# A change to a kernel

A Trainium2 kernel in raw Bass. Each change is traced through the code before it is run; then its result is given, and at the end why.

## The inputs

From the reference program:

~~~python
D_MODEL = 1024
BATCH = 1
SEQ = 256
DEPTH = 1
HEAD_DIM = 64
N_HEADS_TOTAL = D_MODEL // HEAD_DIM
N_HEADS_MOBA = N_HEADS_TOTAL // 2
N_HEADS_SWA = N_HEADS_TOTAL - N_HEADS_MOBA
N_KV_SWA = 2
GQA_GROUP = N_HEADS_SWA // N_KV_SWA
MIX_WIDTH = N_HEADS_TOTAL * HEAD_DIM
MOBA_BLOCK = 256
MOBA_TOPK = 3
MOBA_QCHUNK = 16
SWA_WINDOW = 128
N_BUCKETS = 32
MAX_DISTANCE = 128
D_FF = 4 * D_MODEL
EPS = 1e-6
W_A = N_HEADS_MOBA * HEAD_DIM
W_QB = N_HEADS_SWA * HEAD_DIM
W_KVB = N_KV_SWA * HEAD_DIM
D_IN = 3 * W_A + W_QB + 2 * W_KVB
MLSTM_HEADS = 4
MLSTM_DH = 128
MLSTM_W = MLSTM_HEADS * MLSTM_DH
MLSTM_CHUNK = 128
CONV_W = 5
N_MGATES = 4 * MLSTM_HEADS
DIFF_HEADS = 4
DIFF_DH = 64
DIFF_DV = 2 * DIFF_DH
DIFF_QK_W = DIFF_HEADS * 2 * DIFF_DH
DIFF_W = DIFF_HEADS * DIFF_DV
Q_BLOCK = 128
OFF_MQ = 0
OFF_MK = OFF_MQ + MLSTM_W
OFF_MV = OFF_MK + MLSTM_W
OFF_MO = OFF_MV + MLSTM_W
OFF_MG = OFF_MO + MLSTM_W
OFF_DQ = OFF_MG + N_MGATES
OFF_DK = OFF_DQ + DIFF_QK_W
N_BRANCH = 2
def setup_inputs(seed=0):
    out = dict(first_inputs(seed))
    for name, value in second_inputs(seed + 1).items():
        if name != "x":
            out[name + "_2"] = value
    return out
def setup_inputs(seed=0):
    import zlib
    import numpy as np
    out = dict(_drawn_inputs(seed))
    spreads = {}
    factors = {'sinks': 6.57,
     'b1': 4.704,
     'b2': 8.0,
     'norm_mix_g_2': 6.773,
     'conv_b_2': 8.0,
     'mlstm_norm_g_2': 8.0,
     'diff_lam_2': 5.033,
     'diff_norm_g_2': 8.0,
     'norm_ffn_g_2': 8.0,
     'norm_f_g_2': 5.704}
    for name, (base, spread) in spreads.items():
        noise = np.random.default_rng([zlib.crc32(name.encode()), seed]).standard_normal(out[name].shape)
        drawn = base * np.exp(spread * noise) if base else spread * noise
        out[name] = __import__('jax').numpy.asarray(drawn.astype(out[name].dtype))
    for name, factor in factors.items():
        out[name] = (out[name] * factor).astype(out[name].dtype)
    return out
~~~

## The kernel

This version passes the check below. Parts that the changes do not touch are left out, as marked.

~~~python
from contextlib import ExitStack
import math
import numpy as np
import concourse.bass as bass
from concourse import mybir
ALU = mybir.AluOpType
ACT = mybir.ActivationFunctionType
AX_X = mybir.AxisListType.X
F32 = mybir.dt.float32
BF16 = mybir.dt.bfloat16
F32R = mybir.dt.float32r
P = 128
S = 256
D = 1024
NT = S // P
KD = D // P
HD = 64
# ... lines 18 to 23 left out
EXPERTS = 16
CAP = 32
# ... lines 26 to 35 left out
PRELUDE = N_ADA0 + N_WIN + N_ADA12 + N_WOUT + N_W1 + N_W2 + N_MIX2 + N_GATES2 + N_UP + N_WOUT2
UNIT = 4 * SLOT
# ... lines 38 to 41 left out
GROUP = 4
# ... lines 43 to 63 left out
C_SLOTROW = C_IDENT + P
# ... lines 65 to 71 left out
B_CONVW, B_CONVB, B_NMIX, B_NFFN, B_MLN, B_DNG, B_ROWS = 0, 40, 48, 56, 64, 68, 69
# ... lines 73 to 86 left out
    half = BUCKETS // 2
# ... lines 88 to 93 left out
def build_program(nc, A, out, bias_scratch):
    with ExitStack() as ctx:
        def sb(name, shape, dt=F32):
            return ctx.enter_context(nc.sbuf_tensor(name, shape, dt))
        def sems(text):
            return [ctx.enter_context(nc.semaphore(n)) for n in text.split()]
# ... lines 100 to 102 left out
        ARENA = 16896
        arena = sb("arena", [P, ARENA])
        arena_at = nc.sbuf_base - 4 * ARENA
# ... lines 106 to 112 left out
        slotrow = const[:, C_SLOTROW:C_SLOTROW + CAP]
# ... lines 114 to 118 left out
        xres = sb("xres", [P, NT, D])
        xres_at = nc.sbuf_base - 4 * NT * D
        hT = sb("hT", [P, KD, S])
        hT_at = nc.sbuf_base - 4 * KD * S
        ybuf = sb("ybuf", [P, NT, D])
        work = sb("work", [P, NT, D])
        cols = sb("cols", [P, A_ROWS + B_ROWS])
        colA = cols[:, 0:A_ROWS]
        colB = cols[:, A_ROWS:A_ROWS + B_ROWS]
        ones = sb("ones", [P, P])
        stats = sb("stats", [P, 7, 6])
# ... lines 130 to 134 left out
        crep_at = nc.sbuf_base - 4 * 2 * 256
# ... lines 136 to 143 left out
        router = sb("router", [P, KD, EXPERTS])
# ... lines 145 to 169 left out
        att_logits = hT[:, :, :].rearrange("p k s -> p (k s)")[:, 0:1536].rearrange("p (b h n) -> p b h n", b=2, h=2)
        probs = work[:, :, :].rearrange("p t d -> p (t d)")[:, 0:1536].rearrange("p (b h n) -> p b h n", b=2, h=2)
# ... lines 172 to 185 left out
        mv = view(16768, 16, 2)
        bn6 = view(16800, 16, 6)
        wg = view(9760, KD, 100)
        mixin = ybuf
        hA = nc.alloc_sbuf_tensor_at("hA", [P, 2, MH, S], F32R, offset=hT_at)
        mixT = mixin[:, :, :].rearrange("p t d -> p (t d)").rearrange("p (k s) -> p k s", k=KD)
# ... lines 192 to 200 stand in the diff
        taken = top_rows[0:EXPERTS, 2, :]
        router_s = mgate[:, :, :].rearrange("p k n -> p (k n)")
        aff = router_s[:, 0:32].rearrange("p (t e) -> p t e", t=NT)
        rankc = router_s[:, 32:64].rearrange("p (t e) -> p t e", t=NT)
        best8 = router_s[0:EXPERTS, 64:96].rearrange("p (n m) -> p n m", n=4)
        aff_s = router_s[:, 96:104]
# ... lines 207 to 210 left out
        sixth = [ahead[:, c * D:(c + 1) * D] for c in range(4)] + [ahead_y[:, 0:D], ahead_y[:, D:2 * D], ahead_x, ahead_c]
        expert_rows = nc.alloc_sbuf_tensor_at("expert_rows", [P, 4, 512], F32, offset=xres_at)
        silu, hid, ye = expert_rows[:, 0, :], expert_rows[:, 1, :], expert_rows[:, 3, :]
        hidT = expert_rows[:, 2, :].rearrange("p (c j t) -> p c j t", c=4, j=4)
        PS = ctx.enter_context(nc.psum_tensor("PS", [P, 8, 512], F32))
# ... lines 216 to 221 left out
        (slots_used, ident_in, consts_in, c_in, x_in, rows_in, rows_in_pool, late_in, mg_in, ones_set, cols_turned, cols_set, bias_rows, bias_row_set,
# ... lines 223 to 246 left out
        (logit16, negmax16, exp16, aff_set, aff_rows, best_set, left_set, taken_set, rank_set, rank_cols, sel_set, sel_rest_set,
         weighted_set, seeded, gathered, xe_out) = sems(
# ... lines 249 to 252 left out
        ahead_loaded, ahead_x_loaded, ahead_c_loaded, fourth_factor, fourth_normed, wout2_first, final_set, out_stored = sems("ahead_loaded ahead_x_loaded ahead_c_loaded fourth_factor fourth_normed wout2_first final_set out_stored")
        squared, root_set = sems("squared root_set")
        N1, POST1, N2, POST2, N3, N4, NLAST = range(7)
# ... lines 256 to 259 left out
        normed, turned = sems("normed turned")
        placed = sems("placed_dve placed_act")
        act_rounded, act_split = sems("act_rounded act_split")
        att_rounded, att_split, ff_split = sems("att_rounded att_split ff_split")
        T1, T2, T3, TBRANCH, T4 = range(5)
# ... lines 265 to 277 left out
        def round_slot(eng, g):
            n = SPLIT.index(g)
            arrived(eng, g)
            if n >= 2:
                eng.wait_ge(slots_used, used(SPLIT[n - 2]))
            for piece in pieces():
                nc.scalar.activation(halves(g, 0)[:, piece], slot(g)[:, piece], ACT.Copy).then_inc(slot_rounded, 1)
# ... lines 285 to 291 left out
        def after(g, k=2):
# ... lines 293 to 299 left out
        def halved(u):
            return u in (APART + 1, EXPERTS * UNITS_EACH - 1)
        def second_of(u):
            return 16 * sum(halved(unit_of(n)) for n in range(fill_of(u) % BUFFERS, fill_of(u) + 1, BUFFERS))
        def everywhere(row, n):
            return bass.AP(row.tensor, row.offset, [[0, P], [1, n]])
        class Chain:
            def __init__(self, eng, sem):
                self.eng, self.sem, self.n = eng, sem, 0
            def __call__(self, instruction):
                self.n += 1
                instruction.then_inc(self.sem, 1)
                self.eng.wait_ge(self.sem, self.n)
# ... lines 313 to 318 stand in the diff
        w1, w2 = by_rows(A["w1"][0]), by_rows(A["w2"][0])
        w_in2, w_out2 = by_rows(A["w_in_2"][0]), by_rows(A["w_out_2"][0])
        up_a, up_b = by_rows(A["w_up_a_2"][0]), by_rows(A["w_up_b_2"][0])
        def k8(g):
            return slot(g).rearrange("p (k n) -> p k n", k=KD)
        def k4(g):
# ... lines 325 to 339 left out
        for half in range(2):
# ... lines 341 to 360 left out
        def _(sp):
            sp.dma_start(xres[:, :, :], A["x"][0].rearrange("(t p) d -> p t d", p=P)).then_inc(x_in, 16)
            down = A["w_down_e_2"][0].rearrange("e (q p c) n -> e q p (c n)", q=2, p=P)
            gate_up = [A[n][0].rearrange("e (p h k) n -> e h p (k n)", p=P, h=2) for n in ("w_gate_e_2", "w_up_e_2")]
            for g, (dst, src) in enumerate(loads):
# ... lines 366 to 368 left out
                if g == G_GATES2 + 4:
                    sp.dma_start(ahead[:, :], down[0, 1][:, 0:4 * D]).then_inc(ahead_loaded, 16)
# ... lines 371 to 376 left out
                if g == G_WIN + 8:
                    sp.dma_start(router[:, :, :], A["w_router_2"][0].rearrange("(k p) e -> p k e", p=P)).then_inc(late_in, 16)
                    sp.dma_start(gain_rows[:, :], A["norm_ffn_g_2"][0].rearrange("(p k) -> p k", p=P)).then_inc(late_in, 16)
                    sp.dma_start(mgate[:, :, :], w_in2[:, :, GATE0:GATE0 + 16]).then_inc(mg_in, 16)
                if g == G_ADA12 + 2:
# ... lines 382 to 385 left out
                    sp.dma_start(b2bc, everywhere(A["b2"], D)).then_inc(late_in, 16)
                    sp.dma_start(G1, everywhere(A["norm_gains"][0, 1], D)).then_inc(late_in, 16)
                    sp.dma_start(G2, everywhere(A["norm_gains"][0, 3], D)).then_inc(late_in, 16)
                if g >= RING_P:
                    if g - RING_P in SPLIT:
                        split_done(sp, g - RING_P)
                    else:
                        sp.wait_ge(slots_used, used(g - RING_P))
                sp.dma_start(dst(g), src).then_inc(loaded[g % RING_P], 16)
            for u in range(1, EXPERTS * UNITS_EACH):
                e, kind, n = u // UNITS_EACH, u % UNITS_EACH, fill_of(u)
                b = n % BUFFERS
                if u == 1:
                    sp.wait_ge(mixed, 2)
                    sp.dma_start(ahead_y, down[0, 1][:, 4 * D:6 * D]).then_inc(ahead_loaded, 16)
                if u == 2:
                    split_done(sp, PRELUDE - 3)
                if u == 3:
                    sp.wait_ge(slots_used, PRELUDE)
                if u == APART:
                    sp.wait_ge(logit16, 1)
                    sp.dma_start(ahead_x, down[0, 1][:, 6 * D:7 * D]).then_inc(ahead_x_loaded, 16)
                    sp.wait_ge(rank_cols, 1)
                    sp.dma_start(ahead_c, down[0, 1][:, 7 * D:8 * D]).then_inc(ahead_c_loaded, 16)
# ... lines 410 to 416 left out
                if u == EXPERTS * UNITS_EACH - 1:
                    sp.dma_start(expert_ring[:, FILL[b], 0:4 * D], src[:, 0:4 * D]).then_inc(unit_loaded[b], 16)
                    sp.wait_ge(pairs_used, 2 * unit_of(n - BUFFERS) + 2)
                    for sem, first, last in zip(tail_loaded, (4, 6, 7), (6, 7, 8)):
                        part = slice(first * D, last * D)
                        sp.dma_start(expert_ring[:, FILL[b], part], src[:, part]).then_inc(sem, 16)
                    continue
                for half, sem in enumerate((unit_loaded[b], second_loaded[b])):
                    part = slice(half * UNIT // 2, (half + 1) * UNIT // 2)
                    if half == 1:
                        sp.wait_ge(pairs_used, 2 * unit_of(n - BUFFERS) + 2)
                    sp.dma_start(expert_ring[:, FILL[b], part], src[:, part]).then_inc(sem, 16)
            for t in range(NT):
                for half in range(2):
                    c = slice(512 * half, 512 * (half + 1))
                    sp.wait_ge(final_set, 2 * t + half + 1)
                    sp.dma_start(out[0, t * P:(t + 1) * P, c], work[:, t, c]).then_inc(out_stored, 16)
            sp.wait_ge(out_stored, 16 * 2 * NT)
        @block.tensor
        def _(pe):
            def turn(out_, in_, n=P):
                return nc.tensor.transpose(out_, in_, ident[0:n, 0:n])
# ... lines 439 to 463 left out
            def weights_still(g, bank):
                w = parts(g, KD)
                for m in range(2):
                    mm = channels_out(PS[:, bank, m * S:(m + 1) * S], w, slice(m * P, (m + 1) * P), hR, ALL_K)
                mm.then_inc(slots_used, 1)
            def keep_awake(bank, times):
                for _ in range(times):
                    nc.tensor.matmul(PS[:, bank, 0:S], ident, dist[:, 0:S], start=True, stop=True)
# ... lines 472 to 474 left out
            def raw_channels(g, bank, t):
                for m in range(2):
                    for k in range(KD):
                        mm = nc.tensor.matmul(PS[:, bank, m * S + t * P:m * S + (t + 1) * P],
                                              k8(g)[:, k, m * P:(m + 1) * P], hT[:, k, t * P:(t + 1) * P],
                                              start=(k == 0), stop=(k == KD - 1))
                return mm
            def tokens_still(g, half, bank):
                for t in range(NT):
                    mm = tokens_half(g, half, PS[:, bank + t, :], t)
                mm.then_inc(slots_used, 1)
            def turn_tile(n, src, base, t):
                pe.wait_ge(normed, 2 * n + t + 1)
# ... lines 488 to 495 stand in the diff
                        mm.then_inc(turned, 1)
            def turn_tiles(n, src, base):
                for t in range(NT):
                    turn_tile(n, src, base, t)
            def ada(g, k, bank):
                arrived(pe, g)
                for j in range(4):
                    mm = nc.tensor.matmul(PS[32 * j:32 * j + 32, bank, :], crep[:, k, :],
                                          slot(g)[:, 512 * j:512 * (j + 1)], start=(k == 0), stop=(k == 7),
                                          tile_position=(0, 32 * j))
                mm.then_inc(slots_used, 1)
            def turn_mod(r, bank):
                for q in range(4):
                    mm = turn(PS[:, bank, q * P:(q + 1) * P], modrow[:, r, q * P:(q + 1) * P])
                mm.then_inc(mod_turned, 1)
            pe.wait_ge(crep_set, 1)
            for k in range(8):
                ada(G_ADA0 + k, k, 2)
                if k == 2:
                    pe.wait_ge(ident_in, 16)
                    turn_tiles(T1, work, 4)
                if k == 5:
# ... lines 518 to 520 left out
                    turn(PS[:, 0, A_ROWS:A_ROWS + B_ROWS], rowsB[:, :], B_ROWS).then_inc(cols_turned, 1)
# ... lines 522 to 526 left out
            for t in range(NT):
                pe.wait_ge(placed[0], 2 * T1 + t + 1)
                pe.wait_ge(placed[1], 2 * T1 + t + 1)
# ... lines 530 to 532 left out
            mm.then_inc(slots_used, 1)
            pe.wait_ge(act_split, 2 * T1 + 2)
            for i in range(N_WIN):
# ... lines 536 to 550 left out
                else:
# ... lines 552 to 555 left out
                    mm.then_inc(slots_used, 1)
# ... lines 557 to 578 left out
            def turn_pair(p):
# ... lines 580 to 582 left out
                for h in range(2):
# ... lines 584 to 586 left out
                    turn(PS[:, 2 + h, S:S + P], pr[:, P:S]).then_inc(probs_turned, 1)
# ... lines 588 to 625 left out
            for i in range(2):
                wout(i, 0)
                wout(i, 1).then_inc(slots_used, 1)
# ... lines 629 to 631 left out
            wout(2, 1).then_inc(slots_used, 1)
            wout(3, 1).then_inc(slots_used, 1)
# ... lines 634 to 641 left out
            pe.wait_ge(placed[0], 2 * T2 + 1)
            pe.wait_ge(placed[1], 2 * T2 + 1)
# ... lines 644 to 646 left out
            pe.wait_ge(placed[0], 2 * T2 + 2)
            pe.wait_ge(placed[1], 2 * T2 + 2)
            raw_channels(G_MLP, 0, 1).then_inc(slots_used, 1)
# ... lines 650 to 659 left out
            for half in range(2):
# ... lines 661 to 666 left out
                for i in these:
                    if i < N_W2 - 2:
# ... lines 669 to 671 left out
                        mm.then_inc(slots_used, 1)
# ... lines 673 to 675 left out
            mlp_out(N_W2 - 2, 1, 1).then_inc(slots_used, 1)
            mlp_out(N_W2 - 1, 1, 1).then_inc(slots_used, 1)
            for t in range(NT):
# ... lines 679 to 682 left out
                pe.wait_ge(placed[0], 2 * T3 + t + 1)
                pe.wait_ge(placed[1], 2 * T3 + t + 1)
# ... lines 685 to 691 left out
            mm.then_inc(slots_used, 1)
# ... lines 693 to 767 left out
            def turn_branch(br, bank):
                for t in range(NT):
                    if br == 0:
                        pe.wait_ge(normed, 2 * TBRANCH + t + 1)
# ... lines 772 to 775 left out
                    mm.then_inc(turned, 1)
            def project(i):
# ... lines 778 to 781 left out
                mm.then_inc(slots_used, 1)
# ... lines 783 to 789 left out
            last_gates(1).then_inc(slots_used, 1)
# ... lines 791 to 802 left out
            def seed(t):
                pe.wait_ge(mixed, t + 1)
                for half in range(2):
                    mm = nc.tensor.matmul(PS[:, 4 + 2 * t + half, :], ident, xres[:, t, 512 * half:512 * (half + 1)],
                                          start=True, stop=False, skip_group_check=True)
                mm.then_inc(seeded, 1)
            def wout2(i, t):
                return tokens_half(G_WOUT2 + i, i % 2, PS[:, 4 + 2 * t + i // 2, :], t, seeded=True)
            seed(0)
            pe.wait_ge(act_split, 2 * TMIXED + 1)
            wout2(0, 0)
            seed(1)
            wout2(0, 1).then_inc(slots_used, 1)
# ... lines 816 to 836 stand in the diff
                mm = turn(PS[0:EXPERTS, 1, t * P:(t + 1) * P], aff[:, t, :])
            mm.then_inc(aff_rows, 1)
            keep_awake(3, 10)
            pe.wait_ge(rank_set, 1)
            for t in range(NT):
                mm = turn(PS[:, 0, 32 + t * EXPERTS:32 + (t + 1) * EXPERTS], taken[:, t * P:(t + 1) * P], EXPERTS)
            mm.then_inc(rank_cols, 1)
            def gather(group, ks=range(KD)):
                if group == 0:
                    pe.wait_ge(sel_set, 1)
                else:
                    pe.wait_ge(sel_rest_set, 1)
                for k in ks:
# ... lines 850 to 868 stand in the diff
                    u = UNITS_EACH * e + kind
                    for r in range(4):
                        if r % 2 == 0:
                            unit_arrived(u, r // 2)
                        k = 4 * (kind % 2) + r
                        w = expert_ring[:, FILL[fill_of(u) % BUFFERS], r * SLOT:(r + 1) * SLOT]\
                            .rearrange("p (q n h c) -> p q h n c", q=2, n=P, h=2)
                        for j in range(4):
                            mm = nc.tensor.matmul(PS[32 * j:32 * j + 32, kind // 2, :], xeT[:, e // GROUP % 2, k, own],
                                                  w[:, j // 2, j % 2, :, :], start=(k == 0), stop=(k == KD - 1),
# ... lines 879 to 881 left out
                if e % GROUP == GROUP - 1 and e + 1 < EXPERTS:
                    gather(e // GROUP + 1)
                    pe.wait_ge(xe_out, 2 * (e // GROUP + 2))
                pe.wait_ge(hid_set, e + 1)
                for c in range(4):
                    mm = turn(PS[:, 2, c * P:(c + 1) * P], hid[:, c::4])
# ... lines 888 to 917 left out
                for t in range(NT):
                    for half in range(2):
                        mm = nc.tensor.matmul(PS[:, 4 + 2 * t + half, :], selx[64 * half:64 * half + 64, t * P:(t + 1) * P],
                                              ye[64 * half:64 * half + 64, :], start=False, stop=False,
                                              skip_group_check=True, tile_position=(64 * half, 0))
                    mm.then_inc((scattered_first, scattered)[t], 1)
        @block.vector
        def _(dve):
            V = nc.vector
            then = Chain(dve, dve_chain)
# ... lines 928 to 931 left out
            def norm_tile(n, t, src=xres):
                V.tensor_scalar(work[:, t, :], src[:, t, :], factor(n, t), None, ALU.mult).then_inc(normed, 1)
# ... lines 934 to 936 left out
            def place_tile(n, base, dst, scale, shift, t):
                dve.wait_ge(turned, 4 * n + 2 * t + 1)
                for k in range(4):
                    o, i = dst[:, k, t * P:(t + 1) * P], PS[:, base + 2 * t, k * P:(k + 1) * P]
                    if shift is None:
                        last = V.tensor_scalar(o, i, scale(k), None, ALU.mult)
                    else:
                        last = V.tensor_scalar(o, i, scale(k), shift(k), ALU.mult, ALU.add)
                last.then_inc(placed[0], 1)
            def place(n, base, dst, scale, shift):
                for t in range(NT):
                    place_tile(n, base, dst, scale, shift, t)
            def residue_tile(n, src, t):
                tile = slice(t * P, (t + 1) * P)
                dve.wait_ge(act_rounded, 2 * n + t + 1)
                V.tensor_tensor(hR[:, 1, :, tile], src[:, :, tile], hR[:, 0, :, tile], ALU.subtract).then_inc(act_split, 1)
# ... lines 953 to 959 left out
            V.tensor_copy(crep[:, :, :], cact[:, :].unsqueeze(2).to_broadcast([P, KD, 32])).then_inc(crep_set, 1)
# ... lines 961 to 975 left out
            dve.wait_ge(slots_used, used(G_ADA0 + 7))
# ... lines 977 to 984 left out
            for i in range(N_WIN):
# ... lines 986 to 993 left out
                dve.wait_ge(slots_used, used(G_WIN + (5 if i == 4 else i)))
# ... lines 995 to 1005 left out
            def att_residue(pair):
                dve.wait_ge(att_rounded, pair + 1)
                V.tensor_tensor(hR[:, 1, pair, :], PS[:, 4 + pair % 2, 0:S], hR[:, 0, pair, :], ALU.subtract)\
                    .then_inc(att_split, 1)
            dve.wait_ge(late_in, 16 * 7)
            then(V.tensor_tensor(lambc[:, 0, :], lambc[:, 0, :], lambc[:, 1, :], ALU.mult))
# ... lines 1012 to 1017 stand in the diff
            for p in range(HEADS // 2 + 3):
                if p < HEADS // 2:
                    s = att_s[:, 2 * p:2 * p + 2, :]
                    L = att_logits[:, p % 2, :, :]
                    dve.wait_ge(scored, p + 1)
# ... lines 1023 to 1027 left out
                    V.tensor_reduce(s[:, :, 0], L[:, :, 0:S], AX_X, ALU.max, negate=True)
                    last = V.tensor_reduce(s[:, :, 1], L[:, :, S:384], AX_X, ALU.max, negate=True)
                    if p >= 4:
                        then(last)
                        last = V.tensor_tensor(s[:, :, 0:2], s[:, :, 0:2], sinkneg[:, 2 * p - 8:2 * p - 6].unsqueeze(2)
                                               .to_broadcast([P, 2, 2]), ALU.min)
                    last.then_inc(negmax_set, 1)
                if 1 <= p <= HEADS // 2:
# ... lines 1036 to 1045 left out
                    if g == 4:
                        dve.wait_ge(slots_used, used(G_ADA12 + 7))
# ... lines 1048 to 1050 left out
            dve.wait_ge(slots_used, used(G_ADA12 + 15))
# ... lines 1052 to 1078 left out
            def first_sum(t):
                dve.wait_ge(squared, root_of(POST1, t))
                V.tensor_tensor(ybuf[:, t, 512:D], PS[:, t, :], G1[:, 512:D], ALU.mult).then_inc(y1_gained, 1)
                r = factor(POST1, t)
                dve.wait_ge(y1_gained, t + 2)
                V.scalar_tensor_tensor(xres[:, t, :], ybuf[:, t, :], r, xres[:, t, :], ALU.mult, ALU.add).then_inc(x1_set, 1)
# ... lines 1085 to 1096 left out
            for half in range(2):
                for i in range(half * MLP_HALF, (half + 1) * MLP_HALF):
                    dve.wait_ge(slots_used, used(g_w1(i)))
# ... lines 1100 to 1109 left out
                    V.tensor_tensor(fR[:, 1, c:c + 2, :].rearrange("p m s -> p (m s)"), square[:, i % 2, :],
                                    fR[:, 0, c:c + 2, :].rearrange("p m s -> p (m s)"), ALU.subtract).then_inc(ff_split, 1)
# ... lines 1112 to 1115 left out
            def second_sum(t):
                for c in range(2):
# ... lines 1118 to 1122 left out
                    V.tensor_tensor(work[:, t, half], PS[:, 4 + 2 * t + c, :], G2[:, half], ALU.mult).then_inc(y2_gained, 1)
                r = factor(POST2, t)
                dve.wait_ge(y2_gained, 2 * t + 2)
                V.scalar_tensor_tensor(xres[:, t, :], work[:, t, :], r, xres[:, t, :], ALU.mult, ALU.add).then_inc(x2_set, 1)
# ... lines 1127 to 1165 left out
            for i in range(N_MIX2):
# ... lines 1167 to 1176 left out
                dve.wait_ge(slots_used, used(G_MIX2 + (i + 1 if i in MIX_TOKENS else i)))
# ... lines 1178 to 1269 left out
            for u in range(2 * MH + 1):
# ... lines 1271 to 1277 left out
                if u == MH + 2:
                    dve.wait_ge(osig_set, 1)
                    for t in range(NT):
                        dve.wait_ge(first_centred, t + 1)
                        V.tensor_tensor(work[:, t, 0:MW], work[:, t, 0:MW], vo[:, t, MW:2 * MW], ALU.mult).then_inc(normed, 1)
# ... lines 1283 to 1296 left out
                if u == 2 * MH - 1:
                    dve.wait_ge(first_rounded, 1)
                    V.tensor_tensor(hA[:, 1, :, :], mixT[:, 0:MH, :], hA[:, 0, :, :], ALU.subtract).then_inc(first_split, 1)
# ... lines 1300 to 1308 left out
            dve.wait_ge(turned, 4 * TBRANCH + 3)
            for k in range(4, KD):
                last = V.tensor_scalar(mixT[:, k, 0:P], PS[:, 6, (k - 4) * P:(k - 3) * P], colB[:, B_DNG:B_DNG + 1], None, ALU.mult)
            last.then_inc(placed[0], 2)
            for t in range(NT):
                tile = slice(t * P, (t + 1) * P)
                dve.wait_ge(act_rounded, 2 * TBRANCH + t + 1)
                V.tensor_tensor(hR[:, 1, 4:8, tile], mixT[:, 4:8, tile], hR[:, 0, 4:8, tile], ALU.subtract).then_inc(act_split, 1)
            residue_slot(dve, V, G_UP + 2)
            hflat = hT[:, :, :].rearrange("p k s -> p (k s)")
            yflat = mixT.rearrange("p k s -> p (k s)")
            for i in range(N_UP):
                br, half = i // 2, i % 2
                part = slice(1024 * half, 1024 * (half + 1))
                dve.wait_ge(slots_used, used(G_UP + i))
# ... lines 1324 to 1328 left out
                last = V.tensor_tensor((yflat[:, part], work[:, half, :])[br], ps, gate, ALU.mult)
                if br == 1:
                    then(last)
                    V.tensor_tensor(hflat[:, part], yflat[:, part], work[:, half, :], ALU.add).then_inc(mixed, 1)
                if i < 2:
                    residue_slot(dve, V, (G_UP + 3, G_WOUT2)[i])
            for half in range(2):
                ks = slice(4 * half, 4 * half + 4)
                dve.wait_ge(act_rounded, 2 * TMIXED + half + 1)
# ... lines 1338 to 1357 stand in the diff
                V.max(best8[:, n, :], rows).then_inc(best_set, 1)
                dve.wait_ge(best_set, n + 1)
                V.match_replace(left[:, n % 2, :], best8[:, n, :], rows, -1.0).then_inc(left_set, 1)
                dve.wait_ge(left_set, n + 1)
            V.tensor_scalar(taken, left[:, 1, :], 0.0, None, ALU.is_lt).then_inc(taken_set, 1)
            dve.wait_ge(taken_set, 1)
            V.tensor_tensor_scan(left[:, 0, :], taken, taken, 0.0, ALU.add, ALU.max).then_inc(taken_set, 1)
            dve.wait_ge(taken_set, 2)
            V.tensor_tensor(taken, taken, left[:, 0, :], ALU.mult).then_inc(rank_set, 1)
            def choose(t, e0, e1, rank):
                return V.tensor_tensor(sel[t][:, e0:e1, :], slotrow.unsqueeze(1).to_broadcast([P, e1 - e0, CAP]),
                                       rank.unsqueeze(2).to_broadcast([P, e1 - e0, CAP]), ALU.is_equal)
            def gather_out(group):
                for part in range(2):
                    dve.wait_ge(gathered, 2 * group + part + 1)
                    ks = slice(4 * part, 4 * part + 4)
                    V.tensor_tensor(xeT[:, group % 2, ks, :], PS[:, 2 + part, :].rearrange("p (k n) -> p k n", k=4),
                                    gain_rows[:, ks].unsqueeze(2).to_broadcast([P, 4, GROUP * CAP]), ALU.mult)\
                        .then_inc(xe_out, 1)
            dve.wait_ge(rank_cols, 1)
            for t in range(NT):
                last = choose(t, 0, GROUP, PS[:, 0, 32 + t * EXPERTS:32 + t * EXPERTS + GROUP])
            last.then_inc(sel_set, 1)
            V.tensor_copy(rankc[:, :, :], PS[:, 0, 32:64].rearrange("p (t e) -> p t e", t=NT)).then_inc(taken_set, 1)
            gather_out(0)
            dve.wait_ge(taken_set, 3)
            for t in range(NT):
                last = choose(t, GROUP, EXPERTS, rankc[:, t, GROUP:])
            last.then_inc(sel_rest_set, 1)
            dve.wait_ge(sel_rest_set, 1)
            dve.wait_ge(sel_set, 1)
# ... lines 1389 to 1395 stand in the diff
                dve.wait_ge(silu_set, e + 1)
                V.tensor_tensor(hid[:, :], silu[:, :], PS[:, 1, :], ALU.mult).then_inc(hid_set, 1)
                if e % GROUP == GROUP - 1 and e + 1 < EXPERTS:
                    gather_out(e // GROUP + 1)
                dve.wait_ge(hid_turned, e + 1)
                V.tensor_copy(hidT[:, :, :, :].rearrange("p c j t -> p (c j t)"), PS[:, 2, :]).then_inc(hidT_set, 1)
            dve.wait_ge(gfinal_in, 16)
            for t in range(NT):
                last_x = PS[:, 4 + 2 * t:6 + 2 * t, :].rearrange("p b n -> p (b n)")
                r = factor(NLAST, t)
                for c in (slice(0, 512), slice(512, D)):
                    V.scalar_tensor_tensor(work[:, t, c], last_x[:, c], r, gfinal[:, c], ALU.mult, ALU.mult)\
                        .then_inc(final_set, 1)
        @block.scalar
        def _(act):
            N = nc.scalar
            then = Chain(act, act_chain)
# ... lines 1413 to 1415 left out
            for at, n, name in ((B_CONVB, 8, "conv_b_2"), (B_NMIX, 8, "norm_mix_g_2"),
                                (B_NFFN, 8, "norm_ffn_g_2"), (B_MLN, 4, "mlstm_norm_g_2"), (B_DNG, 1, "diff_norm_g_2")):
                act.dma_start(rowsB[at:at + n, :], A[name][0].rearrange("(c p) -> c p", p=P)).then_inc(rows_in, 16)
            def root(n, t, src, junk):
                N.activation(junk[:, t, :], src[:, t, :], ACT.Square, accum_out=stats[:, n, t:t + 1]).then_inc(squared, 1)
# ... lines 1421 to 1423 left out
            def half_square(n, t, src):
                at = 2 * (POST1, POST2, N4).index(n)
                N.activation((ybuf if n == POST2 else work)[:, t, 0:512], src, ACT.Square, accum_out=half_sq[:, t, at:at + 1]).then_inc(half_squared, 1)
                act.wait_ge(half_squared, at + t + 1)
                N.activation(half_sq[:, t, at + 1:at + 2], half_sq[:, t, at:at + 1], ACT.Identity, scale=1.0 / D,
                             bias=eps[:, :]).then_inc(half_biased, 1)
            def root_rest(n, t, src):
                at = 2 * (POST1, POST2, N4).index(n)
                N.activation((ybuf if n == POST2 else work)[:, t, 512:D], src, ACT.Square, accum_out=stats[:, n, t:t + 1]).then_inc(squared, 1)
                act.wait_ge(half_biased, at + t + 1)
                act.wait_ge(squared, root_of(n, t))
                N.activation(stats[:, n, 2 + t:3 + t], stats[:, n, t:t + 1], ACT.Sqrt, scale=1.0 / D,
                             bias=half_sq[:, t, at + 1:at + 2]).then_inc(root_set, 1)
# ... lines 1437 to 1443 left out
            def place_tile(n, base, dst, scale, shift, t):
                tile = slice(t * P, (t + 1) * P)
                act.wait_ge(turned, 4 * n + 2 * t + 2)
                for k in range(4, KD):
                    last = N.activation(dst[:, k, tile], PS[:, base + 2 * t + 1, (k - 4) * P:(k - 3) * P], ACT.Identity,
                                        scale=scale(k), bias=(0.0 if shift is None else shift(k)))
                last.then_inc(placed[1], 1)
            def round_tile(n, dst, t):
                tile = slice(t * P, (t + 1) * P)
                act.wait_ge(placed[0], 2 * n + t + 1)
                act.wait_ge(placed[1], 2 * n + t + 1)
                N.activation(hR[:, 0, :, tile], dst[:, :, tile], ACT.Copy).then_inc(act_rounded, 1)
            def place(n, base, dst, scale, shift, split=True):
                for t in range(NT):
                    place_tile(n, base, dst, scale, shift, t)
                    if split:
                        round_tile(n, dst, t)
# ... lines 1461 to 1472 left out
            for i in range(N_WIN):
# ... lines 1474 to 1477 left out
                act.wait_ge(slots_used, used(G_WIN + i))
                if i == 5:
                    N.activation(v1[:, 1, 0:512], PS[:, 1, :], ACT.Copy).then_inc(win_out[1], 1)
# ... lines 1481 to 1488 left out
            act.dma_start(ybuf[:, 0, :], everywhere(bg[2 * D:3 * D], D)).then_inc(bg_in, 16)
            act.dma_start(ybuf[:, 1, :], everywhere(bg[5 * D:6 * D], D)).then_inc(bg_in, 16)
            act.wait_ge(lam_dots, 1)
            N.activation(lam[:, 2:4], lam[:, 0:2], ACT.Exp).then_inc(lam_exps, 1)
            for p in range(HEADS // 2 + 2):
# ... lines 1494 to 1513 left out
                if p >= 2:
                    pair = p - 2
                    act.wait_ge(weighed, pair + 1)
                    N.activation(hR[:, 0, pair, :], PS[:, 4 + pair % 2, 0:S], ACT.Copy).then_inc(att_rounded, 1)
# ... lines 1518 to 1522 left out
            act.wait_ge(slots_used, used(G_WOUT + 1))
# ... lines 1524 to 1529 left out
            act.wait_ge(slots_used, used(G_WOUT + 3))
# ... lines 1531 to 1564 left out
            act.wait_ge(slots_used, used(G_MIX2 - 1))
# ... lines 1566 to 1573 left out
            for i in range(N_MIX2):
# ... lines 1575 to 1582 left out
                act.wait_ge(slots_used, used(G_MIX2 + i))
# ... lines 1584 to 1596 left out
                N.activation(dst, src, ACT.Copy).then_inc(mix_out[1], 1)
                R = rows2[0:36, :, :]
                if i == 1:
                    act.wait_ge(gate_rows_set, 1)
                    then(N.activation(R[:, 2, :], R[:, 2, :], ACT.Exp))
                    N.activation(R[:, 2, :], R[:, 2, :], ACT.Ln, bias=1.0).then_inc(gate_ln, 1)
                if i == 5:
                    act.wait_ge(gate_m, 2)
                    N.activation(R[:, 7, :], R[:, 7, :], ACT.Exp, scale=-1.0).then_inc(gate_em, 1)
            round_slot(act, G_MIX2 + N_MIX2 + 1)
            def unit_exps(u):
# ... lines 1608 to 1611 left out
                else:
                    for n in range(4):
                        last = N.activation(E[:, n * S:(n + 1) * S], E[:, n * S:(n + 1) * S], ACT.Exp,
                                            scale=HD ** -0.5, bias=s[:, n:n + 1], accum_out=s[:, 4 + n:5 + n])
# ... lines 1616 to 1620 left out
            for u in range(2 * MH + 1):
                if u >= 1:
# ... lines 1623 to 1625 left out
                    N.activation(combT[:, :, :].rearrange("p j s -> p (j s)"), PS[:, 4, :], ACT.Copy).then_inc(unit_T, 1)
# ... lines 1627 to 1637 left out
                if u == 2 * MH - 1:
                    for t in range(NT):
                        act.wait_ge(turned, 4 * TBRANCH + t + 1)
                        for k in range(MH):
                            last = N.activation(mixT[:, k, t * P:(t + 1) * P], PS[:, t, k * P:(k + 1) * P], ACT.Identity,
                                                scale=colB[:, B_MLN + k:B_MLN + k + 1])
                        last.then_inc(first_placed, 1)
                    act.wait_ge(first_placed, 2)
                    N.activation(hA[:, 0, :, :], mixT[:, 0:MH, :], ACT.Copy).then_inc(first_rounded, 1)
                if u + 1 < 2 * MH:
                    unit_exps(u + 1)
                if u < 2 * MH:
                    round_slot(act, G_GATES2 + u + 2)
                    act.wait_ge(slots_used, used(G_GATES2 + u))
# ... lines 1652 to 1663 left out
            act.wait_ge(turned, 4 * TBRANCH + 4)
            for k in range(4, KD):
                last = N.activation(mixT[:, k, P:S], PS[:, 7, (k - 4) * P:(k - 3) * P], ACT.Identity, scale=colB[:, B_DNG:B_DNG + 1])
            last.then_inc(placed[1], 2)
            for t in range(NT):
                tile = slice(t * P, (t + 1) * P)
                act.wait_ge(placed[t], 2 * TBRANCH + 2)
                N.activation(hR[:, 0, 4:8, tile], mixT[:, 4:8, tile], ACT.Copy).then_inc(act_rounded, 1)
# ... lines 1672 to 1678 left out
            for half in range(2):
                ks = slice(4 * half, 4 * half + 4)
                act.wait_ge(mixed, half + 1)
                if half == 1:
                    act.wait_ge(slots_used, used(G_UP + N_UP - 1))
                N.activation(hR[:, 0, ks, :], hT[:, ks, :], ACT.Copy).then_inc(act_rounded, 1)
# ... lines 1685 to 1708 stand in the diff
                act.wait_ge(pairs_used, 2 * (UNITS_EACH * e + 2))
                if e == 0:
                    act.wait_ge(seeded, 2)
                N.activation(silu[:, :], PS[:, 0, :], ACT.Silu).then_inc(silu_set, 1)
                if e == EXPERTS - GROUP:
                    act.wait_ge(gathered, 2 * EXPERTS // GROUP)
                    act.dma_start(gfinal, everywhere(A["norm_f_g_2"], D)).then_inc(gfinal_in, 16)
                act.wait_ge(selx_turned, e + 1)
                N.activation(selx[:, :], PS[:, 0, 0:S], ACT.Copy).then_inc(selx_ready, 1)
                act.wait_ge(pairs_used, 2 * (UNITS_EACH * e + 6))
                N.activation(ye[:, :], PS[:, 3, :], ACT.Copy).then_inc(ye_set, 1)
            expect(ACT.Sqrt)
            for t in range(NT):
                act.wait_ge((scattered_first, scattered)[t], EXPERTS)
                N.activation(ybuf[:, 1, :], PS[:, 4 + 2 * t:6 + 2 * t, :].rearrange("p b n -> p (b n)"), ACT.Square,
                             accum_out=stats[:, NLAST, t:t + 1]).then_inc(squared, 1)
                act.wait_ge(squared, 2 * NLAST + t + 1)
                N.activation(stats[:, NLAST, 2 + t:3 + t], stats[:, NLAST, t:t + 1], ACT.Sqrt, scale=1.0 / D,
                             bias=eps[:, :]).then_inc(root_set, 1)
        @block.gpsimd
        def _(pool):
            G = nc.gpsimd
            then = Chain(pool, pool_chain)
# ... lines 1732 to 1774 left out
~~~

## The check

Each version is built for the chip and then run in the instruction-level simulator with its race detector on. The run must end, and the outputs must be finite and agree with the reference within bounds. A version can fail by a data race, a semaphore race, a deadlock, NaN or inf, wrong values, a read of memory that it has not written, or a refusal by the build. The simulator fills memory that was never written with NaN and refuses most reads of bytes that still belong to an earlier tile.

## Change 1, to the kernel above

~~~diff
--- before.py
+++ after.py
@@ -192,9 +192,11 @@
         mvt = mv.rearrange("p (t u) c -> p t u c", t=NT)
         b6t = bn6.rearrange("p (t u) c -> p t u c", t=NT)
         UP_BANK = (2, 0, 4, 6)
+        token_hi = nc.alloc_sbuf_tensor_at("token_hi", [P, NT, 4, P], F32R, offset=xres_at)
+        token_lo = nc.alloc_sbuf_tensor_at("token_lo", [P, NT, 4, P], F32R, offset=hT_at)
         xeT = nc.alloc_sbuf_tensor_at("xeT", [P, 2, KD, GROUP * CAP], F32, offset=hT_at)
-        sel = [nc.alloc_sbuf_tensor_at("sel0", [P, EXPERTS, CAP], F32, offset=arena_at + 4 * 16384),
-               nc.alloc_sbuf_tensor_at("sel1", [P, EXPERTS, CAP], F32, offset=crep_at)]
+        sel = [nc.alloc_sbuf_tensor_at("sel0", [P, EXPERTS, CAP], F32R, offset=arena_at + 4 * 16384),
+               nc.alloc_sbuf_tensor_at("sel1", [P, EXPERTS, CAP], F32R, offset=crep_at)]
         weighted = nc.alloc_sbuf_tensor_at("weighted", [P, 2, NT, 4, CAP], F32, offset=const_at + 4 * C_KEEPF)
         top_rows = nc.alloc_sbuf_tensor_at("top_rows", [P, 3, S], F32, offset=const_at + 4 * C_ONEHOT)
         left = top_rows[0:EXPERTS, 0:2, :]
@@ -313,6 +315,8 @@
         def qk_chunks(chunk):
             v = qkT[:, chunk:chunk + 2, :].rearrange("p m (t s) -> p (m t) s", t=NT)
             return v if chunk in (4, 6) else v[:, :, ::-1]
+        def by_eighth(tokens):
+            return tokens.rearrange("p (q k) -> p k q", k=KD)
         def by_rows(w):
             return w.rearrange("(k p) n -> p k n", p=P)
         w_in, w_out, w_ada = by_rows(A["w_in"][0]), by_rows(A["w_out"][0]), A["w_ada"][0]
@@ -488,8 +492,6 @@
                 if n == TBRANCH:
                     pe.wait_ge(diff_normed, t + 1)
                 for k in range(KD):
-                    if n == T4 and k == 4:
-                        pe.wait_ge(fourth_normed, t + 1)
                     mm = turn(PS[:, base + 2 * t + k // 4, (k % 4) * P:(k % 4 + 1) * P],
                               src[:, t, k * P:(k + 1) * P])
                     if k % 4 == 3:
@@ -816,21 +818,34 @@
             pe.wait_ge(act_split, 2 * TMIXED + 2)
             wout2(1, 0)
             wout2(1, 1).then_inc(slots_used, 1)
+            def turn_half(t, half, bank):
+                for k in range(4):
+                    mm = turn(PS[:, bank, k * P:(k + 1) * P], xres[:, t, 512 * half + k * P:512 * half + (k + 1) * P])
+                mm.then_inc(turned, 1)
+            def token_logits(t, ks):
+                for k in ks:
+                    mm = nc.tensor.matmul(PS[:, 0, t * EXPERTS:(t + 1) * EXPERTS], hT[:, k, t * P:(t + 1) * P],
+                                          router[:, k, :], start=(k == 0), stop=(k == KD - 1), skip_group_check=True)
+                return mm
             wout2(2, 0)
+            pe.wait_ge(fourth_normed, 1)
+            turn_half(0, 0, 0)
             wout2(3, 0).then_inc(wout2_first, 1)
+            pe.wait_ge(fourth_normed, 2)
+            turn_half(1, 0, 1)
             wout2(2, 1).then_inc(slots_used, 1)
+            pe.wait_ge(normed, 2 * T4 + 1)
+            turn_half(0, 1, 2)
             wout2(3, 1).then_inc(slots_used, 1)
-            for t in range(NT):
-                turn_tile(T4, work, 0, t)
-                if t == 0:
-                    keep_awake(2, 4)
-            for t in range(NT):
-                pe.wait_ge(placed[0], 2 * T4 + t + 1)
-                pe.wait_ge(placed[1], 2 * T4 + t + 1)
-                for k in range(KD):
-                    mm = nc.tensor.matmul(PS[:, 0, t * EXPERTS:(t + 1) * EXPERTS], hT[:, k, t * P:(t + 1) * P],
-                                          router[:, k, :], start=(k == 0), stop=(k == KD - 1))
-            mm.then_inc(logit16, 1)
+            pe.wait_ge(fourth_factor, 1)
+            pe.wait_ge(placed[0], 2 * T4 + 3)
+            token_logits(0, range(KD))
+            token_logits(1, range(KD // 2))
+            pe.wait_ge(normed, 2 * T4 + 2)
+            turn_half(1, 1, 3)
+            keep_awake(2, 2)
+            pe.wait_ge(placed[0], 2 * T4 + 4)
+            token_logits(1, range(KD // 2, KD)).then_inc(logit16, 1)
             keep_awake(3, 3)
             pe.wait_ge(aff_set, 1)
             for t in range(NT):
@@ -850,19 +865,30 @@
                     o = PS[:, 2 + k // 4, (k % 4) * P:(k % 4 + 1) * P]
                     for t in range(NT):
                         mm = nc.tensor.matmul(o, work[:, t, k::KD], sel[t][:, GROUP * group:GROUP * (group + 1), :]
-                                              .rearrange("p e c -> p (e c)"), start=(t == 0), stop=(t == NT - 1))
+                                              .rearrange("p e c -> p (e c)").bitcast(F32), start=(t == 0), stop=(t == NT - 1))
                     if k % 4 == 3:
                         mm.then_inc(gathered, 1)
+            def first_gather():
+                pe.wait_ge(sel_set, 1)
+                pe.wait_ge(fourth_factor, 5)
+                for k in range(KD // 2):
+                    for t in range(NT):
+                        for part in (token_hi, token_lo):
+                            mm = nc.tensor.matmul(PS[:, 2, k * P:(k + 1) * P], part[:, t, k, :],
+                                                  sel[t][:, 0:GROUP, :].rearrange("p e c -> p (e c)"),
+                                                  start=(t == 0 and part is token_hi), stop=(t == NT - 1 and part is token_lo))
+                mm.then_inc(gathered, 1)
             def unit_arrived(u, half):
                 if half == 0:
                     pe.wait_ge(unit_loaded[fill_of(u) % BUFFERS], first_of(u))
                 elif halved(u):
                     pe.wait_ge(second_loaded[fill_of(u) % BUFFERS], second_of(u))
-            gather(0, range(KD // 2))
+            first_gather()
             for e in range(EXPERTS):
                 own = slice(CAP * (e % GROUP), CAP * (e % GROUP + 1))
                 for kind in range(4):
                     if e == 0 and kind == 1:
+                        pe.wait_ge(fourth_normed, 7)
                         gather(0, range(KD // 2, KD))
                     if e % GROUP == 0 and kind < 2:
                         pe.wait_ge(xe_out, 2 * (e // GROUP) + kind + 1)
@@ -1012,6 +1038,8 @@
             then(V.tensor_tensor(lambc[:, 2, :], lambc[:, 2, :], lambc[:, 3, :], ALU.mult))
             V.tensor_reduce(lam[:, 0:1], lambc[:, 0, :], AX_X, ALU.add)
             V.tensor_reduce(lam[:, 1:2], lambc[:, 2, :], AX_X, ALU.add).then_inc(lam_dots, 1)
+            V.tensor_tensor(router[:, :, :], router[:, :, :], colB[:, B_NFFN:B_NFFN + KD].unsqueeze(2)
+                            .to_broadcast([P, KD, EXPERTS]), ALU.mult).then_inc(fourth_factor, 1)
             dve.wait_ge(bias_copied, 1)
             V.tensor_scalar(sinkneg[:, :], sinkbc[:, :], -1.0, None, ALU.mult).then_inc(sink_turned, 1)
             dve.wait_ge(sink_turned, 1)
@@ -1338,20 +1366,41 @@
                 V.tensor_tensor(hR[:, 1, ks, :], hT[:, ks, :], hR[:, 0, ks, :], ALU.subtract).then_inc(act_split, 1)
             for i in range(1, N_WOUT2):
                 residue_slot(dve, V, G_WOUT2 + i)
-            for t in range(NT):
+            def place_half(n, t, half, bank):
+                dve.wait_ge(turned, 4 * T4 + n + 1)
+                V.tensor_copy(hT[:, 4 * half:4 * half + 4, t * P:(t + 1) * P], PS[:, bank, :].rearrange("p (k s) -> p k s", k=4))\
+                    .then_inc(placed[0], 1)
+            def second_tokens(t):
+                V.tensor_copy(xres[:, t, 512:D], PS[:, 5 + 2 * t, :]).then_inc(normed, 1)
+            def token_factor(t):
                 dve.wait_ge(root_set, root_of(N4, t))
                 V.reciprocal(stats[:, N4, 4 + t:5 + t], stats[:, N4, 2 + t:3 + t]).then_inc(fourth_factor, 1)
-                dve.wait_ge(fourth_factor, t + 1)
-                V.tensor_scalar(work[:, t, 0:512], PS[:, 4 + 2 * t, :], stats[:, N4, 4 + t:5 + t], None, ALU.mult).then_inc(normed, 1)
-                place_tile(T4, 0, hT, lambda k: colB[:, B_NFFN + k:B_NFFN + k + 1], None, t)
+            def token_rest(t):
+                dve.wait_ge(fourth_normed, 4 + 2 * t)
+                V.tensor_tensor(token_lo[:, t, :, :], by_eighth(work[:, t, :])[:, 0:4, :], token_hi[:, t, :, :], ALU.subtract)\
+                    .then_inc(fourth_factor, 1)
+            dve.wait_ge(seeded, 2)
+            place_half(0, 0, 0, 0)
+            dve.wait_ge(wout2_first, 1)
+            second_tokens(0)
+            place_half(1, 1, 0, 1)
+            token_factor(0)
+            place_half(2, 0, 1, 2)
+            dve.wait_ge(slots_used, PRELUDE)
+            second_tokens(1)
+            place_half(3, 1, 1, 3)
+            token_factor(1)
             dve.wait_ge(logit16, 1)
-            V.tensor_reduce(aff_s[:, 0:2], PS[:, 0, 0:32].rearrange("p (t e) -> p t e", t=NT), AX_X, ALU.max, negate=True)\
-                .then_inc(negmax16, 1)
+            then(V.tensor_reduce(aff_s[:, 0:2], PS[:, 0, 0:32].rearrange("p (t e) -> p t e", t=NT), AX_X, ALU.max, negate=True))
+            dve.wait_ge(fourth_factor, 3)
+            V.tensor_tensor(aff_s[:, 0:2], aff_s[:, 0:2], stats[:, N4, 4:6], ALU.mult).then_inc(negmax16, 1)
+            token_rest(0)
             dve.wait_ge(exp16, 1)
             then(V.reciprocal(aff_s[:, 4:6], aff_s[:, 2:4]))
             for t in range(NT):
                 last = V.tensor_scalar(aff[:, t, :], aff[:, t, :], aff_s[:, 4 + t:5 + t], None, ALU.mult)
             last.then_inc(aff_set, 1)
+            token_rest(1)
             dve.wait_ge(aff_rows, 1)
             for n in range(4):
                 rows = PS[0:EXPERTS, 1, 0:S] if n == 0 else left[:, (n + 1) % 2, :]
@@ -1389,7 +1438,7 @@
             for e in range(EXPERTS):
                 for t in range(NT):
                     last = V.tensor_scalar(weighted[:, e % 2, t, :, :],
-                                           sel[t][:, e, :].unsqueeze(1).to_broadcast([P, 4, CAP]),
+                                           sel[t][:, e, :].bitcast(F32).unsqueeze(1).to_broadcast([P, 4, CAP]),
                                            aff[:, t, e:e + 1], None, ALU.mult)
                 last.then_inc(weighted_set, 1)
                 dve.wait_ge(pairs_used, 2 * (UNITS_EACH * e + 4))
@@ -1685,24 +1734,37 @@
             for g in range(G_WOUT2 + 1, G_WOUT2 + N_WOUT2):
                 round_slot(act, g)
             expect(ACT.Sqrt)
+            act.wait_ge(seeded, 2)
             act.wait_ge(slots_used, used(G_WOUT2 + 1))
             for t in range(NT):
+                N.activation(xres[:, t, 0:512], PS[:, 4 + 2 * t, :], ACT.Copy).then_inc(fourth_normed, 1)
+            for t in range(NT):
                 half_square(N4, t, PS[:, 4 + 2 * t, :])
-            for t in range(NT):
-                if t == 0:
-                    act.wait_ge(wout2_first, 1)
-                else:
-                    act.wait_ge(slots_used, PRELUDE)
-                root_rest(N4, t, PS[:, 5 + 2 * t, :])
-                act.wait_ge(fourth_factor, t + 1)
-                N.activation(work[:, t, 512:D], PS[:, 5 + 2 * t, :], ACT.Copy, scale=stats[:, N4, 4 + t:5 + t]).then_inc(fourth_normed, 1)
-            place(T4, 0, hT, lambda k: colB[:, B_NFFN + k:B_NFFN + k + 1], None, split=False)
+            def normalise(t, eighths):
+                N.activation(by_eighth(work[:, t, :])[:, eighths, :], by_eighth(xres[:, t, :])[:, eighths, :], ACT.Copy,
+                             scale=stats[:, N4, 4 + t:5 + t]).then_inc(fourth_normed, 1)
+            def token_round(t):
+                N.activation(token_hi[:, t, :, :], by_eighth(work[:, t, :])[:, 0:4, :], ACT.Copy).then_inc(fourth_normed, 1)
+            act.wait_ge(normed, 2 * T4 + 1)
+            root_rest(N4, 0, xres[:, 0, 512:D])
+            act.wait_ge(fourth_factor, 2)
+            act.wait_ge(fourth_normed, 2)
+            normalise(0, slice(0, KD))
+            act.wait_ge(fourth_normed, 3)
+            act.wait_ge(turned, 4 * T4 + 3)
+            token_round(0)
+            act.wait_ge(normed, 2 * T4 + 2)
+            root_rest(N4, 1, xres[:, 1, 512:D])
             expect(ACT.Exp)
             act.wait_ge(negmax16, 1)
             for t in range(NT):
                 last = N.activation(aff[:, t, :], PS[:, 0, t * EXPERTS:(t + 1) * EXPERTS], ACT.Exp,
-                                    bias=aff_s[:, t:t + 1], accum_out=aff_s[:, 2 + t:3 + t])
+                                    scale=stats[:, N4, 4 + t:5 + t], bias=aff_s[:, t:t + 1], accum_out=aff_s[:, 2 + t:3 + t])
             last.then_inc(exp16, 1)
+            normalise(1, slice(0, 4))
+            act.wait_ge(fourth_normed, 5)
+            token_round(1)
+            normalise(1, slice(4, KD))
             act.wait_ge(exp16, 1)
             expect(ACT.Silu)
             for e in range(EXPERTS):
~~~

### Trace

1. Hunks in order.
 - New views: `token_hi` at `xres_at` and `token_lo` at `hT_at`, 1024 floats each. `sel` becomes F32R.
 - `by_eighth` helper. The T4 case leaves `turn_tile`.
 - PE: `turn_half` to banks 0-3, `token_logits` into bank 0, waits on `fourth_normed`, `normed`, `placed[0]` and `fourth_factor`.
 - PE: `gather` bitcasts `sel`; `first_gather` runs F32R into bank 2; a wait `fourth_normed` 7 is added.
 - DVE: `router` is scaled in place by the gain, giving `fourth_factor` 1. Then `place_half`, `second_tokens`, `token_factor`, `token_rest`; the negated max is multiplied by the factor; `weighted` bitcasts.
 - ACT: copies into `xres`, squares, `normalise`, `token_round`, and Exp with a scale.

2. Aliases. `token_hi[:,0]` is xres floats 0-511, that is `xres[:,0,0:512]`; `token_hi[:,1]` is `xres[:,0,512:1024]`. `token_lo[:,0]` is hT floats 0-511 (k 0,1) and `token_lo[:,1]` floats 512-1023 (k 2,3). `xeT` group 0 covers hT floats 0-1023, and `silu`, `hid` cover the `token_hi` floats. Each needs an order, taken below.

3. Semaphore values.
 - `fourth_factor` is raised only on DVE: router 1, `token_factor(0)` 2, `token_factor(1)` 3, `token_rest(0)` 4, `token_rest(1)` 5.
 - `fourth_normed` only on ACT: xres copies 1, 2; `normalise(0)` 3; `token_round(0)` 4; `normalise(1, 0:4)` 5; `token_round(1)` 6; `normalise(1, 4:8)` 7. `token_rest` waits 4+2t, so 4 and 6, matching.
 - `turned`: four halves in the PE order (t0,h0), (t1,h0), (t0,h1), (t1,h1); `place_half` n=0..3 waits +1..+4 with banks 0,1,2,3 in the same order.
 - `placed[0]` rises four times from 2*T4, and PE waits +3 and +4. `token_logits(0)` needs n=0 and 2, so +3 serves; `token_logits(1, 0:4)` needs n=1; the last part needs +4. All agree.

4. Could the interleaving deadlock? PE `wait_ge(fourth_normed, 1)` needs ACT past `seeded` 2 and `used(G_WOUT2 + 1)`, both raised by earlier PE work. ACT's preceding `round_slot` of slot 3 needs at most the slot two before it. `normed` +1 comes from `second_tokens(0)` after `wout2_first`, raised before PE asks for it; DVE's `place_half(0)` needs `turned` +1, also earlier. `token_factor(0)` needs ACT's `root_rest(0)`, which needs `normed` +1. `slots_used` PRELUDE needs `wout2(3, 1)`, which lies behind `turn_half(0, 1, 2)`, which needs only `normed` +1. `turn_half(1, 1, 3)` needs `second_tokens(1)`; DVE reaches that after `place_half(2)`, whose turn is already issued. ACT's `normalise(0)` needs `fourth_factor` 2, raised without ACT's later work. No cycle appears.

5. PSUM banks. `wout2(i, t)` writes bank 4+2t+i//2. After `wout2(1, 1)` banks 4 and 6 are complete; ACT copies and squares them while PE writes 5 and 7. DVE reads bank 5 after `wout2(3, 0)` while PE fills 7, and bank 7 after PRELUDE. Banks 0-3 are first overwritten after `act_split` 2*TMIXED+2, behind DVE's `mixed` products. `token_logits` overwrites bank 0 after `placed[0]` +3, so its read is done; `keep_awake(2, 2)` follows the bank 2 read and `keep_awake(3, 3)` the bank 3 read at +4. No engine pair meets in a bank.

6. Does the split accumulation in bank 0 lose bits? The Trainium skill's PSUM page says a `first_mm` clears the bits of the whole bank. t=0 has finished all eight k before t=1 starts; t=1's second half follows only writes in banks 3 and 2. In `first_gather` the order per k is hi t0 (start), lo t0, hi t1, lo t1 (stop), and the next k starts after completion. Sums are intact.

7. Overwrites of xres. ACT waits `seeded` 2 before its halves, DVE too before its halves, so the PE seed has read the old rows. `token_round(0)` overwrites `xres[:,0,0:512]` after `fourth_normed` 3 (normalise read it) and `turned` +3 (both t=0 transposes finished). `token_round(1)` overwrites the upper half of t=0 later on the same engine. `hidT` and `ye` lie in `xres[:,1]`; `normalise(1, 4:8)` reads that, and PE waits `fourth_normed` 7 before kind 1 of expert 0, well before `hidT` or `ye` is written. `silu` needs pairs from after `first_gather`. Closed.

8. Overwrites of hT. `place_half` follows DVE's residue reads and `act_rounded`, so ACT's reads are done. `token_rest(0)` comes after `logit16` 1, hence after every matmul on hT. `gather_out(0)` writes `xeT` after `gathered` 1, raised at the end of `first_gather`. `ahead_x` has a hidden address; its DMA waits `logit16`, and nothing printed places it over the token views.

9. Is `work` raced? Squares write junk there; each `normalise` follows with `squared` and `half_squared` waited. `normalise(1, 4:8)` can run while DVE's `token_rest(1)` reads eighths 0:4 of `work[:,1]`. Index q*8+k gives bytes 0-15 of each 32 for one and 16-31 for the other, so the two sets are disjoint though their spans interleave. `gather(0, 4..7)` follows `fourth_normed` 7.

10. Values. `router` is `(k p) e -> p k e` and `colB` column B_NFFN+k is the gain used with channel k by the removed `place`, so the scaled router equals the old scaled hT. With r the reciprocal root, Exp computes exp(r·logit − r·max); r is positive, so the max commutes. DVE waits `fourth_factor` 3 before multiplying, and `negmax16` carries both factors to ACT. `token_hi[p,t,k,q]` = work[q*8+k], the same as `work[:, t, k::KD]`.

11. Early router write. DVE has waited `late_in` 16*7; router, gain, b2bc, G1 and G2 are five visible increments and lines 371 to 376 are left out. The line that sets `colB` is also hidden, but its turn is issued in the first ada loop, far ahead. Nothing printed contradicts either.

12. Legality. DVE and ACT write F32R in SBUF as they do for `hR`, so the F32R matmul operands are rounded by their producers. Both operands of `first_gather` are F32R; `gather` has F32 with bitcast F32. 0 and 1 are exact, and hi plus lo keeps the precision. The scale and bias of Exp are [P,1] operands, which the ScalarE skill page allows. Both inputs of the new two-input DVE operations start at partition 0.

13. Weighing. No count, bank, alias or formula fails. The riskiest new access is `token_rest(1)` beside `normalise(1, 4:8)` on interleaved columns; the slices `0:4` and `4:KD` of `by_eighth` keep the bytes apart. For the alias on hT, `wait_ge(logit16, 1)` and `gathered` close it. The forecast is a pass, with residual doubt in hidden lines for `colB` and `late_in`.

Verdict before the run: it passes the check (chance of passing: 83 in 100).

### Result

The version passed the check.

## Why change 1 passed

A near version read memory that it had not written, or went out of bounds:

~~~text
RuntimeError: Attempt to read data for sbuf tensor sel0_60 (id: 45) accessed memory that's potentially conflicting with
  - picked0_57 (line 197, 
~~~

From that version to this one:

~~~diff
--- before.py
+++ after.py
@@ -195,9 +195,7 @@
         token_hi = nc.alloc_sbuf_tensor_at("token_hi", [P, NT, 4, P], F32R, offset=xres_at)
         token_lo = nc.alloc_sbuf_tensor_at("token_lo", [P, NT, 4, P], F32R, offset=hT_at)
-        picked = [nc.alloc_sbuf_tensor_at("picked0", [P, GROUP, CAP], F32R, offset=arena_at + 4 * 16384),
-                  nc.alloc_sbuf_tensor_at("picked1", [P, GROUP, CAP], F32R, offset=crep_at)]
         xeT = nc.alloc_sbuf_tensor_at("xeT", [P, 2, KD, GROUP * CAP], F32, offset=hT_at)
-        sel = [nc.alloc_sbuf_tensor_at("sel0", [P, EXPERTS, CAP], F32, offset=arena_at + 4 * 16384),
-               nc.alloc_sbuf_tensor_at("sel1", [P, EXPERTS, CAP], F32, offset=crep_at)]
+        sel = [nc.alloc_sbuf_tensor_at("sel0", [P, EXPERTS, CAP], F32R, offset=arena_at + 4 * 16384),
+               nc.alloc_sbuf_tensor_at("sel1", [P, EXPERTS, CAP], F32R, offset=crep_at)]
         weighted = nc.alloc_sbuf_tensor_at("weighted", [P, 2, NT, 4, CAP], F32, offset=const_at + 4 * C_KEEPF)
         top_rows = nc.alloc_sbuf_tensor_at("top_rows", [P, 3, S], F32, offset=const_at + 4 * C_ONEHOT)
@@ -868,5 +866,5 @@
                     for t in range(NT):
                         mm = nc.tensor.matmul(o, work[:, t, k::KD], sel[t][:, GROUP * group:GROUP * (group + 1), :]
-                                              .rearrange("p e c -> p (e c)"), start=(t == 0), stop=(t == NT - 1))
+                                              .rearrange("p e c -> p (e c)").bitcast(F32), start=(t == 0), stop=(t == NT - 1))
                     if k % 4 == 3:
                         mm.then_inc(gathered, 1)
@@ -878,5 +876,5 @@
                         for part in (token_hi, token_lo):
                             mm = nc.tensor.matmul(PS[:, 2, k * P:(k + 1) * P], part[:, t, k, :],
-                                                  picked[t][:, :, :].rearrange("p e c -> p (e c)"),
+                                                  sel[t][:, 0:GROUP, :].rearrange("p e c -> p (e c)"),
                                                   start=(t == 0 and part is token_hi), stop=(t == NT - 1 and part is token_lo))
                 mm.then_inc(gathered, 1)
@@ -1417,5 +1415,5 @@
             V.tensor_tensor(taken, taken, left[:, 0, :], ALU.mult).then_inc(rank_set, 1)
             def choose(t, e0, e1, rank):
-                return V.tensor_tensor((picked[t] if e0 == 0 else sel[t])[:, e0:e1, :], slotrow.unsqueeze(1).to_broadcast([P, e1 - e0, CAP]),
+                return V.tensor_tensor(sel[t][:, e0:e1, :], slotrow.unsqueeze(1).to_broadcast([P, e1 - e0, CAP]),
                                        rank.unsqueeze(2).to_broadcast([P, e1 - e0, CAP]), ALU.is_equal)
             def gather_out(group):
@@ -1441,5 +1439,5 @@
                 for t in range(NT):
                     last = V.tensor_scalar(weighted[:, e % 2, t, :, :],
-                                           sel[t][:, e, :].unsqueeze(1).to_broadcast([P, 4, CAP]),
+                                           sel[t][:, e, :].bitcast(F32).unsqueeze(1).to_broadcast([P, 4, CAP]),
                                            aff[:, t, e:e + 1], None, ALU.mult)
                 last.then_inc(weighted_set, 1)
~~~

The place that could most easily have broken is the storage of the selection matrix. `first_gather` needs an F32R operand, while `gather` and `weighted` read the same bytes as F32. This version keeps one tensor per token tile: `sel` is allocated as F32R, `choose` writes `sel[t][:, e0:e1, :]` for both ranges, `first_gather` reads `sel[t][:, 0:GROUP, :]`, and the F32 readers use `.bitcast(F32)` on that same tensor.

The near version put `picked0` and `picked1` at the offsets of `sel0` and `sel1`. Its `choose` wrote the first four experts under `picked[t]` when `e0 == 0`, and only experts 4 to 15 under `sel[t]`. The remaining group 0 `gather` then read those experts' columns of `sel[t]`, bytes last written through another tensor; the `weighted` loop, from e = 0, would read them too. The message names exactly that pair: a read of `sel0` conflicting with `picked0`. The reading instruction is cut off; likely it is the remaining group 0 `gather`, which comes ahead of the `weighted` read of experts 0 to 3 and reads the same columns.

The deciding rule comes from the message and the check's text: most reads through one tensor name of bytes that still belong to another are refused. The chip sees only addresses, and the near version's views had equal offsets and layout, so harm there is not indicated; not run.

The trace in hindsight. Step 12 came nearest the decisive point, noting "`gather` has F32 with bitcast F32", but it tested dtypes only; that the bytes of `sel` are written and read under one name was never stated. Steps 3 to 8 close orders and aliases of other buffers.

False step: none. In step 7, "`hidT` and `ye` lie in `xres[:,1]`" is right (floats 1024 to 2047), and its other spans recount correctly, as do the counts 1 to 5 and 1 to 7 in step 3. 

Step 11 rests on left-out lines for `colB` and part of `late_in`, step 8 for the address of `ahead_x`, and step 4 for part of `round_slot`'s surroundings. The pass settles these for the simulator's check; nothing on a chip was run.

To carry over. When one buffer must serve as F32R for one matmul and F32 for other readers, check under which tensor name each byte range is written and read; a bitcast of one tensor passed here where a second tensor at the same offset was refused.
